# A change to a kernel

A Trainium2 kernel in raw Bass. Each change is traced through the code before it is run; then its result is given, and at the end why.

## The inputs

From the reference program:

~~~python
D_MODEL = 1024
BATCH = 1
SEQ = 128
DEPTH = 2
DEC_BATCH = 1
DEC_SEQ = 256
PAST_LEN = 128
GRID_W = 64
A_HEADS = 4
A_DH = 64
A_DV = 128
B_HEADS = 8
B_DH = 64
NA_ROWS = 8
NA_COLS = 16
C_HEADS = 4
C_DK = 64
C_DV = 128
RET_CHUNK = 128
N_BRANCH = 3
N_EXPERTS = 16
EXPERT_FF = 1024
EC_FACTOR = 2
ROPE_BASE = 10000.0
EPS = 1e-6
Q_BLOCK = 128
NEG_INF = -1e30
A_QK = A_HEADS * 2 * A_DH
A_V = A_HEADS * A_DV
B_W = B_HEADS * B_DH
C_QK = C_HEADS * C_DK
C_V = C_HEADS * C_DV
D_IN = 2 * A_QK + A_V + 3 * B_W + 2 * C_QK + 2 * C_V + N_BRANCH * D_MODEL
kernel_name = 'hybrid_diffusion_trunk_step'
~~~

The reference program's inputs, by name, type and shape:

~~~text
x_prompt: float32 [1, 128, 1024]
x_sample: float32 [1, 256, 1024]
cache_a_k: float32 [1, 2, 128, 4, 2, 64]
cache_a_v: float32 [1, 2, 128, 4, 128]
cache_b_k: float32 [1, 2, 128, 8, 64]
cache_b_v: float32 [1, 2, 128, 8, 64]
state_c_fwd: float32 [1, 2, 4, 64, 128]
state_c_bwd: float32 [1, 2, 4, 64, 128]
c: float32 [1, 1024]
c_ctx: float32 [1024]
w_mod: float32 [2, 1024, 6144]
b_mod: float32 [2, 6144]
norm_mix: float32 [2, 1024]
norm_ffn: float32 [2, 1024]
w_in: float32 [2, 1024, 7680]
diff_lambda: float32 [2, 4, 64]
diff_norm: float32 [2, 512]
na_rpb: float32 [2, 8, 15, 31]
ret_decay: float32 [2, 2, 4]
ret_norm: float32 [2, 512]
w_proj_a: float32 [2, 512, 1024]
w_proj_b: float32 [2, 512, 1024]
w_proj_c: float32 [2, 512, 1024]
w_out: float32 [2, 1024, 1024]
w_router: float32 [2, 1024, 16]
w_exp_gate: float32 [2, 16, 1024, 1024]
w_exp_up: float32 [2, 16, 1024, 1024]
w_exp_down: float32 [2, 16, 1024, 1024]
norm_final: float32 [1024]
~~~

## The kernel

This version passes the check below. Parts that the changes do not touch are left out, as marked.

~~~python
import math
from contextlib import ExitStack
import numpy as np
import concourse.bass as bass
from concourse import mybir
F32 = mybir.dt.float32
ALU = mybir.AluOpType
ACT = mybir.ActivationFunctionType
AX_X = mybir.AxisListType.X
P = 128
D = 1024
KD = D // P
NBLK = 3
T = NBLK * P
CTX = slice(0, P)
LAT = slice(P, T)
DEPTH = 2
GRID_W = 64
# ... lines 19 to 22 left out
NE = 16
CAP_CTX = 2 * P // NE
CAP_LAT = 2 * (T - P) // NE
# ... lines 26 to 36 left out
EXPERT_BUFFERS = 9
CHAIN_MODS = 3
ADDED = {(0, 0): 4, (0, 1): 7, (1, 0): 4, (1, 1): 7, (2, 0): 4}
# ... lines 40 to 68 left out
    row = (tok // GRID_W).astype(np.float32)[:, None] * freqs
# ... lines 70 to 90 left out
    layer = np.zeros((DEPTH, 2), np.float32)
    for l in range(DEPTH):
        lam_init = 0.8 - 0.6 * math.exp(-0.3 * l)
        layer[l] = lam_init, 1.0 - lam_init
    return t, layer
def build(nc, x_in, cvec, cache_kT, cache_v, state_in_dram, w_mod, layer_vectors, layer_scalars,
# ... lines 97 to 101 left out
    with ctx:
# ... lines 103 to 139 left out
        decay_t = sb("decay_t", [P, 4, 8])
# ... lines 141 to 152 left out
        ident = c_("ident")
# ... lines 154 to 200 left out
        last_hidT = act.rearrange("p (q h s) -> p q h s", q=4, h=2)
        out_lat = [kc_cols[:, half * SLAB:(half + 1) * SLAB] for half in range(2)]
# ... lines 203 to 212 stand in the diff
        TR = [4, 7]
        O = [5, 6]
        X_BANKS = S + Z + O
        XG = [Z[0], Z[1], O[0], O[1]]
        LAST_BANKS = [S[1], TR[0]]
        SC = [Z[0], Z[1], O[0], O[1]]
        def sem(name, per_layer=0):
            s = ctx.enter_context(nc.semaphore(name))
            counts.append((s, per_layer))
            return s
        counts = []
        def from_layer(layer):
            def at(s, n):
                return layer * [k for other, k in counts if other is s][0] + n
            return at
        slab_in = [sem(f"slab_in{i}") for i in range(RING)]
# ... lines 229 to 234 stand in the diff
        rows_in = sem("rows_in")
        x_loaded = sem("x_loaded")
# ... lines 237 to 244 left out
        z_full = sem("z_full")
        z_read = sem("z_read")
# ... lines 247 to 253 stand in the diff
        state_in = sem("state_in", 16)
        bias_in = sem("bias_in", 32)
# ... lines 256 to 266 left out
        sq_added = sem("sq_added")
        sq_summed = sem("sq_summed")
        def added_by(l, mixer):
            return sum(n for norm, n in ADDED.items() if norm < (l, mixer))
        def summed_by(l, mixer):
            return sum(KD - n for norm, n in ADDED.items() if norm < (l, mixer))
# ... lines 273 to 325 left out
        lgT_full = sem("lgT_full", 1)
        lgT_read = sem("lgT_read", 2)
        lg_full = sem("lg_full", 1)
        lg_max = sem("lg_max", 1)
# ... lines 330 to 336 stand in the diff
        hr_ev = sem("hr_ev", 2 * NBLK)
        rows_zero = sem("rows_zero", 1)
        ctx_zero = sem("ctx_zero", 2)
        cg_exp = sem("cg_exp", 1)
# ... lines 341 to 358 left out
        V, A_, G, M = nc.vector, nc.scalar, nc.gpsimd, nc.tensor
        def chain(eng, s):
            n = 0
            def then(ins):
                nonlocal n
                n += 1
                ins.then_inc(s, 1)
                eng.wait_ge(s, n)
            return then
        def transpose(out, in_):
            n = in_.shape[0]
            return M.matmul(out, in_, ident[0:n, 0:n], start=True, stop=True, is_transpose=True)
# ... lines 371 to 384 left out
        CHAIN = [[(0, 10), (1, 0), (1, 2)], [(1, 10), (1, 11)]]
# ... lines 386 to 392 left out
        def b_fill(l):
            m = DENSE_MODS[l]
            steps = [[("norm", l, t), ("z", l, 22 + t)] for t in range(4)] + [[("z", l, 26)], [("z", l, 27)]]
# ... lines 396 to 404 left out
        def chain_fill(l):
            m = CHAIN[l]
            steps = [("mod",) + m[0], ("mod",) + m[1], ("modT",) + m[0]]
# ... lines 408 to 410 left out
        CHAIN_FILL = [chain_fill(l) for l in range(DEPTH)]
# ... lines 412 to 454 left out
        def expert_buffers(l):
            r = [ring_of(l, x) for x in FREED_LAST]
            assert sorted(r) == list(range(RING))
            return [dense_1, dense_2, wide_1, ring_slab(r[0]), dense_0, ring_slab(r[1]), ring_slab(r[2]), ring_slab(r[3]), wide_0]
# ... lines 459 to 465 stand in the diff
        decay_cols = decays[:].rearrange("p c t -> p (c t)")
        SPARE_BLOCKS = ([kc_cols[:, n * SLAB:(n + 1) * SLAB] for n in range(2)] + [decay_cols[:, n * SLAB:(n + 1) * SLAB] for n in range(2)]
                        + [hid] + [const[:, CONST_HEAD + n * SLAB:CONST_HEAD + (n + 1) * SLAB] for n in range(3)])
        def expert_landed(l, i):
            return 16 * (l * OF_BUFFER[i % EXPERT_BUFFERS] + i // EXPERT_BUFFERS + 1)
        def last_in_buffer(b):
            return max(i for i in range(len(IN_PLACES)) if i % EXPERT_BUFFERS == b)
        LAST_DOWN = ((NE - 1, 4), (NE - 1, 5))
        assert EXPERT_ORDER[-2:] == list(LAST_DOWN)
        def whole_slab(x):
            return x.rearrange("p k n -> p (k n)").rearrange("p (k n) -> p k n", k=KD)
        def expert_used(l, i):
            e, s = IN_PLACES[i]
# ... lines 479 to 486 left out
        def wait_slab_free(eng, l, n):
            at = from_layer(l)
            kind, j = SLABS[l][n]
            if kind == "mod":
                eng.wait_ge(z_full, f_of("mod", l, j) + 1)
            elif kind == "w_in" and j < 9:
                last_group = max(g for g, (slab, _, _) in enumerate(Z_GROUPS) if slab == j)
                eng.wait_ge(z_full, f_of("z", l, last_group) + 1)
# ... lines 495 to 500 left out
        with nc.Block() as block:
            @block.sync
            def _(sp):
                def load_half(layer, n, part):
                    to, of = slab_into(layer, n), slab_source(layer, n)
                    half = to.shape[1] // 2
                    rows = slice(half * part, half * (part + 1))
                    sp.dma_start(to[:, rows], of[:, rows]).then_inc((slab_in, slab_rest)[part][n % RING], 16)
# ... lines 509 to 522 left out
                for layer in range(DEPTH):
                    at = from_layer(layer)
                    def load_expert(i):
                        e, s = IN_PLACES[i]
                        w = (w_gate, w_up, w_down)[s // 2]
                        sp.dma_start(BUFFERS[layer][i % EXPERT_BUFFERS], w[layer, e, s % 2]).then_inc(expert_in[i % EXPERT_BUFFERS], 16)
# ... lines 529 to 539 left out
                    def load_last(i):
                        part = i - (len(IN_PLACES) - 2)
                        for half in range(2):
                            rows = slice(half * KD // 2, (half + 1) * KD // 2)
                            signal = (expert_in[i % EXPERT_BUFFERS], last_rest[part])[half]
                            sp.dma_start(whole_slab(BUFFERS[layer][i % EXPERT_BUFFERS])[:, rows], whole_slab(w_down[layer, NE - 1, part])[:, rows]).then_inc(signal, 16)
                    EARLY = 3
                    def buffer_free(i):
                        if i < EARLY:
                            sp.wait_ge(c_done, at(c_done, HEADS_C))
                            sp.wait_ge(ko_st, at(ko_st, 32))
                            sp.wait_ge(v_stored, at(v_stored, 32))
                        elif i == 4:
                            sp.wait_ge(br_full, at(br_full, 3 * KD))
                        elif i == 8:
                            sp.wait_ge(w_full, at(w_full, KD))
                            sp.wait_ge(stored, at(stored, 32))
                        else:
                            wait_slab_free(sp, layer, SLABS[layer].index(FREED_LAST[(3, 5, 6, 7).index(i)]))
                    after_first = len(FIRST_SLABS[layer])
                    early_at = [SLABS[layer].index(x) for x in (("w_in", 13), ("branch", 2), ("w_in", 14))]
                    for n in range(after_first if layer == 0 else 0, len(SLABS[layer])):
# ... lines 562 to 577 left out
                        if n in early_at:
                            buffer_free(early_at.index(n))
# ... lines 580 to 584 left out
                            sp.wait_ge(signal, count)
                        load_slab(layer, n)
                    for c, (l, j) in enumerate(CHAIN[layer]):
# ... lines 588 to 593 stand in the diff
                    w = (w_gate, w_up, w_down)[s // 2][layer, e, s % 2]
                    sp.wait_ge(w_full, at(w_full, KD - 2))
# ... lines 596 to 602 stand in the diff
                        elif i < EXPERT_BUFFERS:
                            buffer_free(i)
                        else:
                            signal, count = expert_used(layer, i - EXPERT_BUFFERS)
                            sp.wait_ge(signal, count)
                        if i >= len(IN_PLACES) - 2:
# ... lines 609 to 618 left out
            def _(pool):
                link = chain(pool, pool_link)
                def add_squares(layer, mixer):
                    at = from_layer(layer)
                    pool.wait_ge(sq_ready, at(sq_ready, mixer * KD + 2))
                    G.tensor_tensor(sum_sq, squared[0], squared[1], ALU.add).then_inc(sq_added, 2)
                    for k in range(2, ADDED[layer, mixer]):
                        pool.wait_ge(sq_added, added_by(layer, mixer) + k)
                        pool.wait_ge(sq_ready, at(sq_ready, mixer * KD + k + 1))
                        G.tensor_tensor(sum_sq, sum_sq, squared[k % 4], ALU.add).then_inc(sq_added, 1)
                add_squares(0, 0)
                for layer in range(DEPTH):
# ... lines 631 to 636 left out
                    G.tensor_tensor(in_decay[:], in_decay[:], bwd_decay[:], ALU.add).then_inc(in_decay_ready, 1)
                    pool.wait_ge(bias_in, at(bias_in, 32))
                    for b in bias:
                        rows = b.rearrange("p h (r c) -> p (h r) c", c=GRID_W)
                        G.tensor_tensor(rows, rows, c_("window").unsqueeze(1).to_broadcast([P, 32, GRID_W]), ALU.add).then_inc(bias_ready, 1)
                    pool.wait_ge(cg_exp, at(cg_exp, 1))
                    G.tensor_scalar(cg_sig, cg_sig, 1.0, None, ALU.add).then_inc(cg_one, 1)
# ... lines 644 to 648 left out
                    for rows in out_ctx:
                        G.memset(rows, 0.0).then_inc(ctx_zero, 1)
                    add_squares(layer + 1, 0)
            @block.tensor
            def _(pe):
                def norm_part(bank, mixer, k, of_layer=None):
                    l = layer if of_layer is None else of_layer
                    added = ADDED[l, mixer]
                    pe.wait_ge(sq_ready, from_layer(l)(sq_ready, mixer * KD + k + 1))
                    M.matmul(psum[:, bank, 0:T], ones, squared[k % 4], start=k == added and k < KD - 1, stop=k == KD - 1).then_inc(sq_summed, 1)
                def norm_added(bank, mixer, of_layer=None):
                    l = layer if of_layer is None else of_layer
                    added = ADDED[l, mixer]
                    pe.wait_ge(sq_added, added_by(l, mixer) + added)
                    M.matmul(psum[:, bank, 0:T], ones, sum_sq, start=added == KD - 1, stop=False)
                def norm_sum(bank, mixer, of_layer=None):
                    l = layer if of_layer is None else of_layer
                    for k in range(ADDED[l, mixer], KD - 1):
                        norm_part(bank, mixer, k, of_layer)
                    norm_added(bank, mixer, of_layer)
                    norm_part(bank, mixer, KD - 1, of_layer)
                pe.wait_ge(c_ready, 1)
                pe.wait_ge(head_in, 16)
                for layer in range(DEPTH):
# ... lines 673 to 682 left out
                            pe.wait_ge(z_read, f - 1)
                        return filler_bank(f)
# ... lines 685 to 691 stand in the diff
                            pe.wait_ge(chain_in[c], 16 * (layer + 1))
                            w = whole_slab(BUFFERS[layer][CHAIN_AT[c]])
                        else:
                            n = SLABS[l].index(("mod", j))
# ... lines 696 to 707 stand in the diff
                        for c in range(4):
                            last = transpose(psum[:, filler_bank(f), c * P:(c + 1) * P], mod_rows(l, j)[:, c * P:(c + 1) * P])
                        last.then_inc(z_full, 1)
                    def z_first_half(g):
# ... lines 712 to 714 left out
                        for k in range(KD // 2):
                            if g == 0:
                                chunk_ready_wait(pe, layer, k)
                            M.matmul(psum[:, filler_bank(f_of("z", layer, g)), 0:T], ring[:, n % RING, k, g * P:(g + 1) * P], hT[:, k, :],
                                     start=k == 0, stop=False)
                    def z_group(l, g):
# ... lines 721 to 726 left out
                        cols = slice(j * P, (j + 1) * P)
                        begun = g < BEGUN[l]
                        for k in range(KD // 2 if begun else 0, KD):
# ... lines 730 to 733 left out
                            if kind == "T":
                                last = M.matmul(psum[:, bank, 0:T], ring[:, n % RING, k, cols], hT[:, k, :], start=k == 0, stop=k == KD - 1)
                            else:
                                last = M.matmul(psum[:, bank, :], hT[:, k, cols], ring[:, n % RING, k, :], start=k == 0, stop=k == KD - 1)
                        last.then_inc(z_full, 1)
                    def a_norm(l, t):
                        f = f_of("norm", l, t)
                        pe.wait_ge(a_sq, at(a_sq, t + 1))
                        M.matmul(psum[:, bank_free(f), 0:T], ones, square[:, t % 2, :], start=True, stop=True).then_inc(z_full, 1)
                    def fill(step):
                        for kind, l, i in step:
                            {"mod": mod_slab, "modT": mod_transposed, "z": z_group, "norm": a_norm}[kind](l, i)
# ... lines 746 to 767 left out
                    def scores(n):
# ... lines 769 to 774 left out
                        halves = [(i, slice(64 * i, 64 * i + 64)) for i in range(2)]
# ... lines 776 to 888 left out
                    def c_mean(h):
# ... lines 890 to 894 left out
                        M.matmul(psum[:, TR[0], 0:T], ones, c_raw[:, h % 2, :], start=True, stop=True).then_inc(cmean_full, 1)
                    def c_var(h):
# ... lines 897 to 899 left out
                        M.matmul(psum[:, TR[1], 0:T], ones, square[:, h % 2, :], start=True, stop=True).then_inc(cvar_full, 1)
# ... lines 901 to 926 left out
                    def router_part(chunks):
                        pe.wait_ge(w_read, at(w_read, chunks[-1] + 1))
                        for g, cols in enumerate((CTX, LAT)):
                            for k in chunks:
                                q = k % 4
                                last = M.matmul(psum[32 * q:32 * q + 32, (O[0], TR[1])[g], cols], router_scaled[:, g, k, :], xT[:, k, cols], start=k < 4, stop=k >= 4)
                        return last
                    for j in range(KD):
# ... lines 935 to 942 left out
                        for k in range(KD):
                            if j == 0:
                                pe.wait_ge(br_read, at(br_read, 2 * KD + k + 1))
                            last = M.matmul(psum[:, S[j % 2], 0:T], w_halves[:, j % 4 // 2, k, (j % 2) * P:(j % 2 + 1) * P], merged[:, k, :],
                                            start=k == 0, stop=k == KD - 1)
                        last.then_inc(w_full, 1)
                        if j == 1:
# ... lines 950 to 952 left out
                            for k in range(KD):
                                q = k % 4
                                last = M.matmul(psum[32 * q:32 * q + 32, O[0], 0:2], w_r[:, k, :], modT_all[:, layer, 24 + k, :], start=k < 4, stop=k >= 4)
                            last.then_inc(shift_full, 1)
                        if j == 5:
                            pe.wait_ge(router_ready, at(router_ready, 2))
# ... lines 959 to 975 stand in the diff
                    last.then_inc(lg_full, 1)
                    pe.wait_ge(rs_ready, at(rs_ready, 2))
                    for b in range(NBLK):
                        last = M.matmul(psum[:, TR[0], 2 * b:2 * b + 2], rs[:, b * P:(b + 1) * P], ident[:, 0:2], start=True, stop=True)
                    last.then_inc(rs_col_full, 1)
# ... lines 981 to 988 stand in the diff
                        x_transposed(n)
                    pe.wait_ge(hr_ev, at(hr_ev, 4))
# ... lines 991 to 999 stand in the diff
                    else:
                        keep_busy(3)
                    def gather(quad):
                        pe.wait_ge(pick_ready, at(pick_ready, quad + 1))
                        if quad == 0:
                            pe.wait_ge(z_read, f_of(*CHAIN_FILL[layer][EARLY_CHAIN[layer] - 1]) + 1)
# ... lines 1006 to 1009 left out
                        for half in range(2):
                            chunks = range(4 * half, 4 * half + 4)
                            for k in chunks:
                                for b in (1, 2):
                                    last = M.matmul(psum[:, XG[half], (k % 4) * P:(k % 4 + 1) * P], x_rows[:, b, k * P:(k + 1) * P],
                                                    pick[:, b].rearrange("p e s -> p (e s)"), start=b == 1, stop=b == 2)
                            last.then_inc(xg_full, 1)
                            for k in chunks:
                                last = M.matmul(psum[:, XG[2 + half], (k % 4) * HALF:(k % 4 + 1) * HALF], x_rows[:, 0, k * P:(k + 1) * P],
                                                pick[:, 0, :, 0:CAP_CTX], start=True, stop=True)
                            last.then_inc(xg_full, 1)
                    def product(expert, s0, bank, signal, lhsT, between=None):
                        for s in (s0, s0 + 1):
# ... lines 1023 to 1027 left out
                            else:
                                i = IN_PLACES.index((expert, s))
                                w = BUFFERS[layer][i % EXPERT_BUFFERS]
# ... lines 1031 to 1036 stand in the diff
                            for kk in range(KD // 2):
                                k = (s % 2) * (KD // 2) + kk
                                for half in range(2):
                                    last = M.matmul(psum[HALF * half:HALF * (half + 1), bank, :], lhsT(k),
                                                    SPARE_BLOCKS[2 * kk + half] if spare else w[:, kk, half * SLAB:(half + 1) * SLAB], start=k == 0, stop=k == KD - 1)
# ... lines 1042 to 1057 left out
                    def hidden_transposed(expert):
# ... lines 1059 to 1061 left out
                        for q in range(4):
                            last = transpose(psum[:, TR[0], q * P:(q + 1) * P], hid[:, q * P:(q + 1) * P])
# ... lines 1064 to 1071 left out
                    def last_down_product():
                        pe.wait_ge(ht_read, at(ht_read, NE))
                        for part in range(2):
                            i = IN_PLACES.index(LAST_DOWN[part])
                            w = whole_slab(BUFFERS[layer][i % EXPERT_BUFFERS])
                            pe.wait_ge(expert_in[i % EXPERT_BUFFERS], expert_landed(layer, i))
# ... lines 1078 to 1091 left out
                    def scatter(quad):
# ... lines 1093 to 1098 left out
                        for n in range(KD):
# ... lines 1100 to 1106 left out
                            M.matmul(psum[:, SC[n % 4], LAT], out_lat[n // 4][:, cols], pick_gT[:, LAT], start=True, stop=True).then_inc(sc_full, 1)
# ... lines 1108 to 1130 left out
            def _(sc):
                link = chain(sc, act_link)
                def squares(layer, mixer):
                    at = from_layer(layer)
                    first = mixer * KD
                    for k in range(KD):
# ... lines 1137 to 1140 left out
                        if k >= 4:
                            sc.wait_ge(sq_added, added_by(layer, mixer) + max(2, k - 3))
# ... lines 1143 to 1151 left out
                for layer in range(DEPTH):
                    at = from_layer(layer)
                    modT, scale_mix, scale_ffn = modT_all[:, layer], scale_mix_all[:, layer], scale_ffn_all[:, layer]
                    def inverse_rms(bank, n):
                        sc.wait_ge(sq_summed, summed_by(layer, n - 1) + KD - ADDED[layer, n - 1])
# ... lines 1157 to 1166 left out
                    def read_mod(l, j):
                        f = f_of("mod", l, j)
                        sc.wait_ge(z_full, f + 1)
# ... lines 1170 to 1174 left out
                    def read_modT(l, j):
                        f = f_of("modT", l, j)
                        sc.wait_ge(z_full, f + 1)
# ... lines 1178 to 1180 left out
                    def read_z(l, g):
                        slab, j, kind = Z_GROUPS[g]
                        f = f_of("z", l, g)
                        sc.wait_ge(z_full, f + 1)
# ... lines 1185 to 1191 left out
                    def read_norm(l, t):
                        f = f_of("norm", l, t)
                        sc.wait_ge(z_full, f + 1)
# ... lines 1195 to 1216 left out
                    def decay_logs():
# ... lines 1218 to 1221 left out
                        A_.activation(decay_t[:, 2], decay_t[:, 1], ACT.Ln, bias=c_("one")).then_inc(ln_ready, 1)
# ... lines 1223 to 1251 left out
                    sc.dma_start(new_ak[layer], zT[:, AK:AK + 4, CTX]).then_inc(ko_st, 16)
# ... lines 1253 to 1266 left out
                    def read_pT(n):
# ... lines 1268 to 1271 left out
                        A_.activation(probsT[:, n % 2, 0, 0:keys], psum[:, TR[0], 0:keys], ACT.Copy).then_inc(pT_act, 1)
# ... lines 1273 to 1301 left out
                    sc.dma_start(new_bk[layer], zT[:, BK:BK + 4, CTX]).then_inc(ko_st, 16)
# ... lines 1303 to 1307 left out
                    A_.activation(ctx_state.rearrange("p d c e -> p (d c e)"), psum[:, TR[0], :], ACT.Copy).then_inc(st_ev, 1)
# ... lines 1309 to 1311 left out
                    for m in range(3 * KD):
# ... lines 1313 to 1316 left out
                        if 3 <= m <= HEADS_C + 2:
# ... lines 1318 to 1321 left out
                            A_.activation(c_rs[:, h % 2, :], psum[:, TR[1], 0:T], ACT.Ln, scale=1.0 / P, bias=c_("eps")).then_inc(crs, 1)
# ... lines 1323 to 1338 left out
                    A_.activation(aff, aff, ACT.Exp).then_inc(lg_exp, 1)
                    sc.wait_ge(rs_col_full, at(rs_col_full, 1))
                    A_.activation(rs_columns, psum[:, TR[0], 0:6], ACT.Copy).then_inc(rs_col_read, 1)
# ... lines 1342 to 1369 left out
                    for e in range(NE):
# ... lines 1371 to 1376 left out
                        if e + 1 < NE:
                            sc.wait_ge(ht_full, at(ht_full, e + 1))
                            A_.activation(hidT.rearrange("p q h s -> p (q h s)"), psum[:, TR[0], :], ACT.Copy).then_inc(ht_read, 1)
                        if e + 2 == NE:
                            sc.wait_ge(ht_full, at(ht_full, NE))
                            A_.activation(act, psum[:, TR[0], :], ACT.Copy).then_inc(ht_read, 1)
# ... lines 1383 to 1387 left out
                        for half in range(2):
                            last = A_.activation(out_lat[half][SLOTS * nth:SLOTS * (nth + 1)], psum[HALF * half:HALF * half + CAP_LAT, TR[1], :], ACT.Copy)
                        last.then_inc(down_act, 1)
                    for part in range(2):
                        sc.wait_ge(down_full, at(down_full, 2 * NE - 1 + part))
                        for side in range(2):
                            cols = slice(side * SLAB // 2, (side + 1) * SLAB // 2)
                            last = A_.activation(out_lat[part][SLOTS * (QUAD - 1):SLOTS * QUAD, cols],
                                                 psum[HALF * side:HALF * side + CAP_LAT, LAST_BANKS[part], 0:SLAB // 2], ACT.Copy)
# ... lines 1397 to 1401 left out
                link(A_.activation(rs[:], psum[:, TR[0], 0:T], ACT.Ln, scale=1.0 / D, bias=c_("eps")))
                A_.activation(rs[:], rs[:], ACT.Exp, scale=-0.5).then_inc(rs_ready, 1)
# ... lines 1404 to 1410 stand in the diff
                    cols = slice(4 * first, 4 * (last + 1))
                    n = 4 * (last + 1 - first)
                    of = mod_columns[:, 32 * first:32 * (last + 1)].rearrange("p (c q g) -> p c g q", q=4, g=2)
                    then(V.reduce_sum(modT_all[:, l, cols, :], of, axis=AX_X))
                    then(V.tensor_tensor(modT_all[:, l, cols, :], modT_all[:, l, cols, :],
                                         vecT_all[:, l, cols].unsqueeze(2).to_broadcast([P, n, 2]), ALU.add))
                def finish_first(l, part):
                    finish_mods(l, part, part)
                    finish_mods(l, 2 + part, 2 + part)
                    finish_scale(l, scale_mix_all, slice(8 + 4 * part, 12 + 4 * part), slice(48 + 4 * part, 52 + 4 * part),
                                 slice(4 * part, 4 * part + 4)).then_inc(mod1_ready, 1)
                def finish_scale(l, out, rows, gain, chunks=slice(0, KD)):
                    n = chunks.stop - chunks.start
                    return V.scalar_tensor_tensor(out=out[:, l, chunks], in0=modT_all[:, l, rows, :], scalar=1.0,
                                                  in1=vecT_all[:, l, gain].unsqueeze(2).to_broadcast([P, n, 2]), op0=ALU.add, op1=ALU.mult)
                dve.wait_ge(head_in, 16)
                dve.wait_ge(x_loaded, 16)
                for layer in range(DEPTH):
                    at = from_layer(layer)
                    modT, scale_mix, scale_ffn, vecT = modT_all[:, layer], scale_mix_all[:, layer], scale_ffn_all[:, layer], vecT_all[:, layer]
                    def normed():
                        dve.wait_ge(rs_ready, at(rs_ready, 1))
                        def modulated(chunks):
                            for k in chunks:
                                dve.wait_ge(norm_mul, at(norm_mul, k + 1))
                                for g, cols in enumerate((CTX, LAT)):
                                    last = V.tensor_scalar(hT[:, k, cols], hT[:, k, cols], scale_mix[:, k, g:g + 1], modT[:, k, g:g + 1],
                                                           ALU.mult, ALU.add)
# ... lines 1439 to 1452 left out
                    def decays():
# ... lines 1454 to 1460 left out
                        V.tensor_tensor(decay_t[:, 0], decay, decay_t[:, 3], ALU.max).then_inc(abs_ready, 1)
# ... lines 1462 to 1467 left out
                        V.tensor_tensor(decay, decay_t[:, 3], decay_t[:, 2], ALU.subtract).then_inc(decay_ready, 1)
                        dve.wait_ge(decay_ready, at(decay_ready, 1))
                    for c in range(8):
# ... lines 1471 to 1475 left out
                        for q in range(4):
                            quadrant, other = slice(32 * q, 32 * q + 32), slice(32 * (q ^ 1), 32 * (q ^ 1) + 32)
                            V.tensor_tensor(tmp[other, c % 2, 0:2 * P], zT[quadrant, ROTATED[c], LAT], c_("sin")[quadrant], ALU.mult).then_inc(rope_part, 1)
                        dve.wait_ge(rope_part, at(rope_part, 4 * c + 4))
                        then(V.tensor_tensor(zT[:, ROTATED[c], LAT], zT[:, ROTATED[c], LAT], c_("cos"), ALU.mult))
                        V.tensor_tensor(zT[:, ROTATED[c], LAT], zT[:, ROTATED[c], LAT], tmp[:, c % 2, 0:2 * P], ALU.add).then_inc(rope_done, 1)
# ... lines 1482 to 1501 left out
                    def normalise(n):
# ... lines 1503 to 1507 left out
                        if mixer == 0:
                            then(V.tensor_tensor(small[:, n % 2, 6:7], small[:, n % 2, 5:6], lamb[:, 5:6], ALU.mult))
                            then(V.tensor_scalar(p1, p1, small[:, n % 2, 6:7], None, ALU.mult))
                            V.scalar_tensor_tensor(out=p0, in0=p0, scalar=small[:, n % 2, 4:5], in1=p1, op0=ALU.mult, op1=ALU.add).then_inc(p_ready, 1)
# ... lines 1512 to 1517 left out
                    for t in range(A_STEPS):
# ... lines 1519 to 1521 left out
                        if 1 <= t <= UNITS:
# ... lines 1523 to 1526 left out
                            V.tensor_copy(probsT[:, n % 2, 1, 0:keys], psum[:, TR[1], 0:keys]).then_inc(pT_dve, 1)
# ... lines 1528 to 1535 left out
                    for kind, (b, d) in enumerate(((0, 0), (0, 1), (1, 0), (2, 1))):
                        rows = psum[:, S[b // 2], (b % 2) * 2 * P:(b % 2 + 1) * 2 * P].rearrange("p (h e) -> p h e", h=4)
# ... lines 1538 to 1547 left out
                    for d in range(2):
                        for c in range(2):
                            V.scalar_tensor_tensor(out=state1[:, d, c, :], in0=state0[:, d, c, :], scalar=chunk_decay[:, d, c:c + 1],
                                                   in1=psum[:, TR[1], d * 2 * P + c * P:d * 2 * P + (c + 1) * P],
                                                   op0=ALU.mult, op1=ALU.add).then_inc(st1_ready, 1)
                    finish_mods(layer, 4, 9)
                    finish_scale(layer, scale_ffn_all, slice(32, 40), slice(56, 64)).then_inc(mod2_ready, 1)
                    dve.wait_ge(mod2_ready, at(mod2_ready, 1))
                    for m in range(3 * KD):
# ... lines 1557 to 1570 left out
                        if 2 <= m <= HEADS_C + 1:
                            h = m - 2
                            dve.wait_ge(cmean_full, at(cmean_full, h + 1))
                            V.scalar_tensor_tensor(out=c_raw[:, h % 2, :], in0=psum[:, TR[0], 0:T], scalar=-1.0 / P, in1=c_raw[:, h % 2, :],
                                                   op0=ALU.mult, op1=ALU.add).then_inc(ccen, 1)
# ... lines 1576 to 1583 left out
                        then(V.tensor_scalar(g, g, 1.0, None, ALU.add))
                        then(V.reciprocal(g, g))
# ... lines 1586 to 1588 left out
                        else:
                            then(V.tensor_tensor(g, g, psum[:, Z[0], 0:T], ALU.mult))
                            V.tensor_tensor(merged[:, j, :], merged[:, j, :], g, ALU.add).then_inc(br_read, 1)
# ... lines 1592 to 1594 left out
                    for j in range(KD):
# ... lines 1596 to 1603 left out
                        dve.wait_ge(w_full, at(w_full, j + 1))
                        for g, cols in enumerate((CTX, LAT)):
                            last = V.scalar_tensor_tensor(out=xT[:, j, cols], in0=psum[:, S[j % 2], cols], scalar=modT[:, 16 + j, g:g + 1],
# ... lines 1607 to 1612 stand in the diff
                    V.tensor_tensor(tmp[:, 1, LAT], psum[:, TR[1], LAT], rs[:, LAT], ALU.mult).then_inc(lgT_read, 1)
                    dve.wait_ge(lg_full, at(lg_full, 1))
                    logits = psum[:, O[1], 0:NBLK * NE].rearrange("p (b e) -> p b e", b=NBLK)
                    per_block = small[:].rearrange("p a b -> p (a b)")
                    wide = [P, NBLK, NE]
                    then(V.reduce_max(per_block[:, 0:3], logits, axis=AX_X))
                    V.tensor_tensor(aff, logits, per_block[:, 0:3].unsqueeze(2).to_broadcast(wide), ALU.subtract).then_inc(lg_max, 1)
                    dve.wait_ge(lg_exp, at(lg_exp, 1))
                    then(V.reduce_sum(per_block[:, 4:7], aff, axis=AX_X))
# ... lines 1622 to 1654 stand in the diff
                    dve.wait_ge(rows_zero, at(rows_zero, 1))
                    def choose(quad):
                        experts = slice(QUAD * quad, QUAD * (quad + 1))
                        shape = [P, NBLK, QUAD, SLOTS]
                        if quad:
                            dve.wait_ge(xg_full, at(xg_full, 4 * quad))
                            dve.wait_ge(pgT_full, at(pgT_full, quad))
                        V.tensor_tensor(pick, c_("slot").unsqueeze(1).unsqueeze(1).to_broadcast(shape),
                                        slot_of[:, :, experts].unsqueeze(3).to_broadcast(shape), ALU.is_equal).then_inc(pick_ready, 1)
                        dve.wait_ge(pick_ready, at(pick_ready, quad + 1))
                        V.tensor_tensor(pick_g, pick, aff[:, :, experts].unsqueeze(3).to_broadcast(shape), ALU.mult).then_inc(pick_g_ready, 1)
                    def read_gathered(quad):
                        for part in range(2):
                            dve.wait_ge(xg_full, at(xg_full, 4 * quad + 2 * part + 2))
                            for q in range(4):
                                k = 4 * part + q
                                last = V.tensor_scalar(xgT_by_slot[:, QUAD * k:QUAD * (k + 1), CAP_LAT:ROWS],
                                                       psum[:, XG[2 + part], q * HALF:(q + 1) * HALF].rearrange("p (e s) -> p e s", s=CAP_CTX),
                                                       scale_ffn[:, k, 0:1], modT[:, 24 + k, 0:1], ALU.mult, ALU.add)
# ... lines 1674 to 1680 left out
                    def residual(quad):
                        for n in range(KD):
                            dve.wait_ge(sc_full, at(sc_full, KD * quad + n + 1))
                            for g, cols in enumerate((CTX, LAT)):
# ... lines 1685 to 1738 left out
def kernel(**inputs):
# ... lines 1740 to 1763 left out
    def slabs(w, n):
        d, rows, cols = w.shape
# ... lines 1766 to 1768 left out
    def down_slabs(w):
        rows = _np.array(expert_slabs(w))
        columns = w[:, NE - 1].reshape(DEPTH, KD, P, 2, SLAB).transpose(0, 3, 2, 1, 4)
# ... lines 1772 to 1774 left out
        columns = w.reshape(DEPTH, KD, P, 2, 2, SLAB // 2).transpose(0, 3, 2, 4, 1, 5)
# ... lines 1776 to 1815 left out
~~~

## The check

Each version is built for the chip and then run in the instruction-level simulator with its race detector on. The run must end, and the outputs must be finite and agree with the reference within bounds. A version can fail by a data race, a semaphore race, a deadlock, NaN or inf, wrong values, a read of memory that it has not written, or a refusal by the build. The simulator fills memory that was never written with NaN and refuses most reads of bytes that still belong to an earlier tile.

## Change 1, to the kernel above

~~~diff
--- before.py
+++ after.py
@@ -203,10 +203,11 @@
         out_ctx = [flat(q_decay), flat(in_decay)]
         aff = routing[:, 0:NBLK * NE].rearrange("p (b e) -> p b e", b=NBLK)
         slot_of = routing[:, NBLK * NE:2 * NBLK * NE].rearrange("p (b e) -> p b e", b=NBLK)
-        best = decay_t[:].rearrange("p a h -> p (a h)")[:, 0:16]
+        best = decay_t[:].rearrange("p a h -> p (a h)")[:, 0:8]
         left = square[:, 0, :]
         chosen = square[:, 1, :]
         place = tmp[:, 0, :]
+        LAT_ROWS, CTX_ROWS = slice(0, NE), slice(32, 32 + NE)
         psum = ctx.enter_context(nc.psum_tensor("psum", [P, 8, SLAB], F32))
         Z = [0, 1]
         S = [2, 3]
@@ -229,6 +230,7 @@
         slab_rest = [sem(f"slab_rest{i}") for i in range(RING)]
         spare_in = sem("spare_in", 64)
         split_in = sem("split_in", 16)
+        quarter_in = sem("quarter_in", 16)
         expert_in = [sem(f"expert_in{i}") for i in range(EXPERT_BUFFERS)]
         last_rest = [sem(f"last_rest{i}", 16) for i in range(2)]
         chain_in = [sem(f"chain_in{i}") for i in range(CHAIN_MODS)]
@@ -247,7 +249,6 @@
         y_ready = sem("y_ready")
         y_act = sem("y_act")
         y_dve = sem("y_dve")
-        top_link = [sem("top_link_ctx"), sem("top_link_lat")]
         router_in = sem("router_in", 16)
         keys_in = sem("keys_in", 16)
         values_in = sem("values_in", 16)
@@ -330,7 +331,7 @@
         lg_exp = sem("lg_exp", 1)
         aff_ready = sem("aff_ready", 1)
         affT_full = sem("affT_full", 1)
-        slots_ready = sem("slots_ready", 2)
+        slots_ready = sem("slots_ready", 1)
         slots_tr = sem("slots_tr", 1)
         slots_ev = sem("slots_ev", 1)
         hr_tr = sem("hr_tr", 2 * NBLK)
@@ -459,7 +460,7 @@
         BUFFERS = [expert_buffers(l) for l in range(DEPTH)]
         def ring_position(l, r):
             return (3, 5, 6, 7)[[ring_of(l, x) for x in FREED_LAST].index(r)]
-        SPLIT = 7
+        SPLIT, QUARTER = 7, 8
         CHAIN_AT = [3, 4, 5, 6, 7, 8]
         IN_PLACES = [x for i, x in enumerate(EXPERT_ORDER) if i != SPARE]
         OF_BUFFER = [len([i for i in range(len(IN_PLACES)) if i % EXPERT_BUFFERS == b]) for b in range(EXPERT_BUFFERS)]
@@ -588,6 +589,9 @@
                         buffer_free(CHAIN_AT[c])
                         sp.dma_start(whole_slab(BUFFERS[layer][CHAIN_AT[c]]), w_mod[l, j]).then_inc(chain_in[c], 16)
                     load_spare()
+                    e, s = IN_PLACES[QUARTER]
+                    quarter_w = (w_gate, w_up, w_down)[s // 2][layer, e, s % 2]
+                    sp.dma_start(BUFFERS[layer][QUARTER][:, 3:4], quarter_w[:, 3:4]).then_inc(quarter_in, 16)
                     buffer_free(SPLIT - 1)
                     load_expert(SPLIT - 1)
                     e, s = IN_PLACES[SPLIT]
@@ -596,7 +600,9 @@
                     sp.dma_start(BUFFERS[layer][SPLIT][:, 0:2], w[:, 0:2]).then_inc(split_in, 16)
                     buffer_free(SPLIT)
                     sp.dma_start(BUFFERS[layer][SPLIT][:, 2:4], w[:, 2:4]).then_inc(expert_in[SPLIT], 16)
-                    for i in [8, 3, 4, 5] + list(range(EXPERT_BUFFERS, len(IN_PLACES))):
+                    buffer_free(QUARTER)
+                    sp.dma_start(BUFFERS[layer][QUARTER][:, 0:3], quarter_w[:, 0:3]).then_inc(expert_in[QUARTER], 16)
+                    for i in [3, 4, 5] + list(range(EXPERT_BUFFERS, len(IN_PLACES))):
                         if i in CHAIN_AT[0:len(CHAIN[layer])]:
                             l, j = CHAIN[layer][CHAIN_AT.index(i)]
                             sp.wait_ge(z_full, f_of("mod", l, j) + 1)
@@ -685,7 +691,7 @@
                     def keep_busy(times):
                         for _ in range(times):
                             M.matmul(psum[:, S[0], 0:P], ident, ones, start=True, stop=True)
-                    def mod_slab(l, j):
+                    def mod_slab(l, j, halves=(0, 1)):
                         f = f_of("mod", l, j)
                         if (l, j) in CHAIN[layer]:
                             c = CHAIN[layer].index((l, j))
@@ -696,12 +702,13 @@
                             slab_here(n, l)
                             w = ring[:, n % RING]
                         bank = bank_free(f)
-                        for half in range(2):
+                        for half in halves:
                             for q in range(4):
                                 k = 4 * half + q
                                 last = M.matmul(psum[32 * q:32 * q + 32, bank, :], silu_c[:, k, :], w[:, k, :],
                                                 start=half == 0, stop=half == 1)
-                        last.then_inc(z_full, 1)
+                        if halves[-1]:
+                            last.then_inc(z_full, 1)
                     def mod_transposed(l, j):
                         f = f_of("modT", l, j)
                         pe.wait_ge(z_read, max(f_of("mod", l, j) + 1, f - 1))
@@ -959,17 +966,17 @@
                             pe.wait_ge(shift_read, at(shift_read, 1))
                             router_part(range(4))
                     norm_added(TR[0], 1)
+                    mod_slab(*CHAIN[layer][0], (0,))
+                    norm_part(TR[0], 1, KD - 1)
+                    router_part(range(4, KD)).then_inc(lgT_full, 1)
                     pe.wait_ge(shift_ready, at(shift_ready, 3))
                     M.matmul(psum[:, O[1], 0:NBLK * NE], ones, router_shift.rearrange("p g e -> p (g e)"), start=True, stop=False)
-                    router_part(range(4, KD - 1))
-                    norm_part(TR[0], 1, KD - 1)
-                    router_part(range(KD - 1, KD)).then_inc(lgT_full, 1)
                     def x_transposed(n):
                         b, half = divmod(n, 2)
                         for q in range(4):
                             last = transpose(psum[:, X_BANKS[n], q * P:(q + 1) * P], xT[:, 4 * half + q, b * P:(b + 1) * P])
                         last.then_inc(hr_tr, 1)
-                    fill(CHAIN_FILL[layer][0:1])
+                    mod_slab(*CHAIN[layer][0], (1,))
                     pe.wait_ge(lgT_read, at(lgT_read, 2))
                     for b in range(NBLK):
                         last = M.matmul(psum[:, O[1], b * NE:(b + 1) * NE], tmp[:, 1, b * P:(b + 1) * P], c_("gather_experts"), start=False, stop=b == NBLK - 1)
@@ -981,8 +988,9 @@
                     x_transposed(0)
                     x_transposed(1)
                     pe.wait_ge(aff_ready, at(aff_ready, 1))
-                    for b in range(NBLK):
-                        last = transpose(psum[0:NE, TR[1], b * P:(b + 1) * P], aff[:, b, :])
+                    M.matmul(psum[CTX_ROWS, TR[1], 0:P], aff[:, 0, :], ident, start=True, stop=True)
+                    for b in range(1, NBLK):
+                        last = transpose(psum[LAT_ROWS, TR[1], (b - 1) * P:b * P], aff[:, b, :])
                     last.then_inc(affT_full, 1)
                     pe.wait_ge(z_read, f_of(*CHAIN_FILL[layer][0]) + 1)
                     for n in range(2, 2 * NBLK):
@@ -991,9 +999,10 @@
                     fill(CHAIN_FILL[layer][1:EARLY_CHAIN[layer]])
                     pe.wait_ge(hr_ev, at(hr_ev, 2 * NBLK))
                     keep_busy((0, 8)[layer])
-                    pe.wait_ge(slots_ready, at(slots_ready, 2))
-                    for b in range(NBLK):
-                        last = transpose(psum[:, TR[0], b * NE:(b + 1) * NE], place[0:NE, b * P:(b + 1) * P])
+                    pe.wait_ge(slots_ready, at(slots_ready, 1))
+                    M.matmul(psum[:, TR[0], 0:NE], place[CTX_ROWS, 0:P], ident[CTX_ROWS, CTX_ROWS], start=True, stop=True, is_transpose=True)
+                    for b in range(1, NBLK):
+                        last = transpose(psum[:, TR[0], b * NE:(b + 1) * NE], place[LAT_ROWS, (b - 1) * P:b * P])
                     last.then_inc(slots_tr, 1)
                     if layer == 0:
                         fill(CHAIN_FILL[layer][EARLY_CHAIN[layer]:])
@@ -1031,6 +1040,8 @@
                                 pe.wait_ge(expert_in[i % EXPERT_BUFFERS], expert_landed(layer, i))
                                 if i == SPLIT:
                                     pe.wait_ge(split_in, at(split_in, 16))
+                                if i == QUARTER:
+                                    pe.wait_ge(quarter_in, at(quarter_in, 16))
                             if expert % QUAD == 0 and s < 2:
                                 pe.wait_ge(xg_act, at(xg_act, 2 * (expert // QUAD) + s + 1))
                                 pe.wait_ge(xg_dve, at(xg_dve, 2 * (expert // QUAD) + s + 1))
@@ -1404,7 +1415,6 @@
             @block.vector
             def _(dve):
                 then = chain(dve, dve_link)
-                steps = [0, 0]
                 def finish_mods(l, first, last):
                     dve.wait_ge(vec_in, 16)
                     dve.wait_ge(z_read, f_of("modT", l, last) + 1)
@@ -1607,6 +1617,8 @@
                                                           in1=xT[:, j, cols], op0=ALU.mult, op1=ALU.add)
                         last.then_inc(w_read, 1)
                     dve.wait_ge(w_read, at(w_read, KD))
+                    dve.wait_ge(sq_added, added_by(layer, 1) + ADDED[layer, 1])
+                    V.memset(left[0:CTX_ROWS.stop, 0:2 * P], -1.0)
                     dve.wait_ge(rs_ready, at(rs_ready, 2))
                     dve.wait_ge(lgT_full, at(lgT_full, 1))
                     V.tensor_tensor(tmp[:, 1, CTX], psum[:, O[0], CTX], rs[:, CTX], ALU.mult).then_inc(lgT_read, 1)
@@ -1622,33 +1634,16 @@
                     then(V.reciprocal(per_block[:, 8:11], per_block[:, 4:7]))
                     V.tensor_tensor(aff, aff, per_block[:, 8:11].unsqueeze(2).to_broadcast(wide), ALU.mult).then_inc(aff_ready, 1)
                     dve.wait_ge(affT_full, at(affT_full, 1))
-                    rows = slice(0, NE)
-                    then(V.tensor_copy(left[rows], psum[rows, TR[1], 0:T]))
-                    parts = ((CTX, CAP_CTX), (LAT, CAP_LAT))
-                    def then_of(part, ins):
-                        steps[part] += 1
-                        ins.then_inc(top_link[part], 1)
-                    def wait_for(part):
-                        if steps[part]:
-                            dve.wait_ge(top_link[part], steps[part])
+                    then(V.tensor_copy(left[LAT_ROWS, 0:2 * P], psum[LAT_ROWS, TR[1], 0:2 * P]))
+                    then(V.tensor_copy(left[CTX_ROWS, 0:P], psum[CTX_ROWS, TR[1], 0:P]))
                     for r in range(CAP_LAT // 8):
-                        for part, (cols, cap) in enumerate(parts):
-                            if r < cap // 8:
-                                wait_for(part)
-                                then_of(part, V.max(best[rows, 8 * part:8 * part + 8], left[rows, cols]))
-                        for part, (cols, cap) in enumerate(parts):
-                            if r < cap // 8:
-                                wait_for(part)
-                                then_of(part, V.match_replace(left[rows, cols], best[rows, 8 * part:8 * part + 8], left[rows, cols], -1.0))
-                    for part, (cols, cap) in enumerate(parts):
-                        wait_for(part)
-                        then_of(part, V.tensor_scalar(chosen[rows, cols], left[rows, cols], 0.0, None, ALU.is_lt))
-                    for part, (cols, cap) in enumerate(parts):
-                        wait_for(part)
-                        then_of(part, V.tensor_tensor_scan(place[rows, cols], chosen[rows, cols], chosen[rows, cols], 0.0, ALU.add, ALU.max))
-                    for part, (cols, cap) in enumerate(parts):
-                        wait_for(part)
-                        V.tensor_tensor(place[rows, cols], place[rows, cols], chosen[rows, cols], ALU.mult).then_inc(slots_ready, 1)
+                        rows = slice(0, CTX_ROWS.stop) if r < CAP_CTX // 8 else LAT_ROWS
+                        then(V.max(best[rows], left[rows, 0:2 * P]))
+                        then(V.match_replace(left[rows, 0:2 * P], best[rows], left[rows, 0:2 * P], -1.0))
+                    rows = slice(0, CTX_ROWS.stop)
+                    then(V.tensor_scalar(chosen[rows, 0:2 * P], left[rows, 0:2 * P], 0.0, None, ALU.is_lt))
+                    then(V.tensor_tensor_scan(place[rows, 0:2 * P], chosen[rows, 0:2 * P], chosen[rows, 0:2 * P], 0.0, ALU.add, ALU.max))
+                    V.tensor_tensor(place[rows, 0:2 * P], place[rows, 0:2 * P], chosen[rows, 0:2 * P], ALU.mult).then_inc(slots_ready, 1)
                     dve.wait_ge(slots_tr, at(slots_tr, 1))
                     V.tensor_copy(slot_of, psum[:, TR[0], 0:NBLK * NE].rearrange("p (b e) -> p b e", b=NBLK)).then_inc(slots_ev, 1)
                     dve.wait_ge(slots_ev, at(slots_ev, 1))
~~~

### Trace

1. The diff in order:
   - `best` narrows to 8 columns. `LAT_ROWS` is 0:16 and `CTX_ROWS` is 32:48.
   - `quarter_in` is new (16 per layer). `top_link` goes. `slots_ready` becomes 1 per layer. `QUARTER = 8`.
   - SP: block 3 of `BUFFERS[layer][8]` (`wide_0`) is fetched early, and blocks 0:3 after `buffer_free(8)`. Index 8 leaves the later list.
   - PE: `mod_slab` takes `halves`. The first half moves between `norm_added` and `norm_part`, and the second stays at the old fill. The `O[1]` shift product moves after `lgT_full`.
   - PE: context affinities go to `psum[32:48, TR[1], 0:128]` and latent to `psum[0:16, TR[1], 0:256]`. The way back reads `place` at partitions 32:48 and 0:16 into `TR[0]`.
   - `product` waits on `quarter_in` for i == 8.
   - DVE: `left[0:48, 0:256]` is filled with -1.0 early. One selection over 48 rows replaces two interleaved ones.

2. Split load counts. `expert_in[8]` still gets one +16 for i = 8, from the 0:3 piece. `quarter_in` gets +16 per layer from its own DMA. `product` waits `expert_landed(layer, 8)`, then `at(quarter_in, 16)`, which is 16 and then 32. Each DMA has its own semaphore, so one DMA's partial increments cannot fill the other's count. Later users of buffer 8 start at i = 17 and wait for `expert_used(layer, 8)`, which follows both waits. The layer 1 quarter load follows layer 0's loads on SP. The counts close.

3. Are the bytes of `wide_0[:, 3:4]` free that early? A buffer has four blocks of 1024 floats, so block 3 is floats 3072:4096. `buffer_free(8)` waits `w_full` KD and `stored` 32. The `w_full` wait protects what the output products read: `w_halves` and `merged`.
   - `w_halves` is 2 × 8 × 256 = 4096 floats. The SPLIT code frees blocks 0:2 of buffer 7 at `w_full` KD-2. Products j = 4, 5 use half 0 and j = 6, 7 use half 1, so this fits `w_halves` lying in buffer 7.
   - `merged` is 8 × 384 = 3072 floats, exactly blocks 0:3. That fits the cut at 3.

   The allocation lines and the source behind `stored` are left out, so the layout is an inference. Whether `stored` covers block 3 cannot be read either. No printed line shows a conflict, and the risk stays on the list.

4. Split modulation product. `CHAIN[0][0] = (0, 10)`. With `halves=(0,)`, k = 0..3 runs with `start=True` into quadrants q = 0..3, and `halves[-1]` is 0, so nothing is incremented. With `halves=(1,)`, k = 4..7 runs with `start=False`, and the last matmul increments `z_full`. SP reuses the buffer on `z_full` >= f + 1, after both halves.
   - Does a `start=True` clear the open sums in between? The matmuls between go to `TR[0]` (norm), `O[0]` and `TR[1]` (router) and `O[1]` (shift). The old fill sat inside the open `O[1]` group and beside the DVE reads of `O[0]` and `TR[1]`. The unchanged wait on `CHAIN_FILL[layer][0]` stands before x transposes 2..5, whose banks are `Z + O`. That points to a Z bank, which nothing in between touches. `filler_bank` is left out.

5. Could the earlier half deadlock? It needs `chain_in[0]`, a DMA behind `buffer_free(3)`, a slab release. The chain DMAs stand before `load_spare` and the quarter load on SP. No printed wait in front of them needs `lgT_full`. `bank_free(f)` waits an older `z_read`. It closes on the printed lines.

6. Router reorder. `router_part(range(4, KD))` waits `w_read` 8 and uses q = 0..3 with `start=False`, adding to k = 0..3. Its last matmul signals `lgT_full`. PE completes matmuls in order, so the norm sum and both router banks are done. The shift product opens `O[1]` with `start=True`, and the three gather products follow after `lgT_read`. `lg_full` covers both.

7. Early memset of `left`, which is `square[:, 0, :]`. Who may still read it? The new wait is `added_by(layer, 1) + ADDED[layer, 1]`: for layer 0, 4 + 7 = 11. Pool gives 4 for norm (0, 0), then 2 + 5 = 7, so 11 is reached. PE needs the same value for `norm_added`, so no new cycle appears.
   - If `squared[0]` shares these bytes, its uses are k = 0 and k = 4, both added by Pool before 11. PE reads only `squared[3]` (k = 7) and `sum_sq`. The definitions of `squared` and `sum_sq` are left out. The wait fits the first aliasing and would not protect `sum_sq`.

8. Does the memset land before the copies over it? It has no increment, but later DVE instructions do (`lgT_read`, `lg_max`, the links), and DVE waits on several of them before `affT_full`. The Trainium skill calls DVE's queue strict FIFO, so a finished later instruction implies a finished memset.

9. Selection by hand. `CAP_CTX` is 16 and `CAP_LAT` is 32. Rounds 0 and 1 use rows 0:48, and rounds 2 and 3 use rows 0:16. Context rows are marked 16 times and latent rows 32 times.
   - Rows 16:32 hold -1 throughout, and replacing -1 by -1 changes nothing. Context columns 128:256 hold -1, which cannot beat a positive softmax value.
   - `chosen` is 1 in that padding, but the context scan runs left to right, so columns 0:128 are unaffected. PE reads only `place[32:48, 0:128]`.
   - Each step before the final product uses `then`, so read-after-write on DVE is waited. All two-input instructions start both inputs at partition 0. `best` is 8 wide, as `max` needs.
   - Every byte of rows 0:48, columns 0:256 is written before it is read.

10. Transpose in. The context matmul has lhsT `aff[:, 0, :]` (128 × 16) and rhs `ident` (128 × 128), giving 16 × 128 at partition 32, a legal column tile. Its value is aff times one plus zeros. Latent b = 1, 2 go to quadrant 0 columns 0:256. Quadrants 0 and 1 have separate written bits. The earlier DVE read of `TR[1]` is closed by `lgT_read` 2. DVE copies PSUM 32:48 to SBUF 32:48 and waits `affT_full`.

11. Transpose out. `place[32:48, 0:128]` with `ident[32:48, 32:48]` has both operands at partition 32, K = 16, giving 128 × 16 in `TR[0]` columns 0:16. Then two transposes come from partition 0 into columns 16:48. Are these different row tiles into one bank? They are: row tile 32, then row tile 0, same bank and quadrants, nothing between them. The Trainium skill (the PSUM page) says different row tiles may not write one bank at the same time and that software must order them; on silicon this can raise a collision. Whether the simulator treats two PE instructions in queue order as a conflict is not shown. The bytes are disjoint and matmuls complete in program order, so values are right. This stays an open exposure to B.

12. `slots_ready`: one increment per layer, and the only printed wait asks `at(slots_ready, 1)`, which is 1 and then 2. No printed line uses `top_link` any more.

13. Weighing. Counts, values, shapes and initialisation close. Three race exposures remain: the two row tiles in `TR[0]`, block 3 of `wide_0`, and the aliasing behind the early memset. None is certain from printed lines. The cut at exactly 3072 floats and the added `sq_added` wait fit the sizes. The riskiest new access is the write of `wide_0[:, 3:4]`, closed only by the inferred 3072-float extent of `merged`. The forecast is a pass, with a data race as the main alternative.

Verdict before the run: it passes the check (chance of passing: 70 in 100).

### Result

The version failed with a data race.

~~~text
PsumBankConflict: PSUM bank conflict (core 0): PE WRITE(psum) and the earlier PE WRITE(psum) both use PSUM bank 4, partitions 0-31, and nothing orders them: the earlier instruction is PE instruction #1168 and engine PE is only synchronized with PE instructions through #1155. PSUM collision: two Tensor Engine matmuls from different row tiles (stationary operands at SBUF partitions 32 and 0, tiling mode 32x128) write the same PSUM bank quadrant (partitions 0-127 and 0-127) without ordering. The PE array runs different row tiles of one tiling mode concurrently; on trn2 this is NRT error 1004 (PSUM_COLLISION) at 4 or more fp32 columns per matmul and silently wrong sums at 1-2 columns.
Prior Instruction I-2337 :  PE Matmult wait:S[slots_ready]>=1 out=[dt.float32@psum_set+2048:[[4096, 128], [1, 16]]] in=[dt.float32@const_set+61408:[[1918, 16], [1, 16]], dt.float32@tmp_set+24576:[[768, 16], [1, 128]]] start_tensor_calc=True stop_tensor_calc=True is_transpose=True tile_size=(32, 128) tile_position=(32, 0) 
Current Instruction I-2338 :  PE Matmult out=[dt.float32@psum_set+2064:[[4096, 128], [1, 16]]] in=[dt.float32@const_set:[[1918, 16], [1, 16]], dt.float32@tmp_set:[[768, 16], [1, 128]]] start_tensor_calc=True stop_tensor_calc=True is_transpose=True tile_size=(32, 128) tile_position=(0, 0) 
~~~

## Trying a fix

Step 11 found it: bank 4 is `TR[0]`. I-2337 reads `place[CTX_ROWS, 0:P]` at `tmp_set+24576`, partition 32; I-2338 reads partition 0. Both write all 128 partitions. The repair has PE wait for the first matmul's completion before the second; one semaphore does that.

~~~diff
--- before.py
+++ after.py
@@ -333,4 +333,5 @@
         affT_full = sem("affT_full", 1)
         slots_ready = sem("slots_ready", 1)
+        ctx_slots_tr = sem("ctx_slots_tr", 1)
         slots_tr = sem("slots_tr", 1)
         slots_ev = sem("slots_ev", 1)
@@ -1001,5 +1002,6 @@
                     keep_busy((0, 8)[layer])
                     pe.wait_ge(slots_ready, at(slots_ready, 1))
-                    M.matmul(psum[:, TR[0], 0:NE], place[CTX_ROWS, 0:P], ident[CTX_ROWS, CTX_ROWS], start=True, stop=True, is_transpose=True)
+                    M.matmul(psum[:, TR[0], 0:NE], place[CTX_ROWS, 0:P], ident[CTX_ROWS, CTX_ROWS], start=True, stop=True, is_transpose=True).then_inc(ctx_slots_tr, 1)
+                    pe.wait_ge(ctx_slots_tr, at(ctx_slots_tr, 1))
                     for b in range(1, NBLK):
                         last = transpose(psum[:, TR[0], b * NE:(b + 1) * NE], place[LAT_ROWS, (b - 1) * P:b * P])
~~~

The context transpose completes before PE issues the latent ones, which share row tile 0. The count is 1 in layer 0 and 2 in layer 1, and the increment stands before its wait, so no cycle arises. With `top_link` gone, the semaphore total equals that of the passing version. The other new bank writes contract over all 128 partitions. The early quarter load and the memset in layer 1 remain possible hidden races, but a pass is more likely. Chance of passing: 85 in 100.

The patched version passed the check.

The run confirms that the wait on `ctx_slots_tr` closes the conflict, in both layers; the patched version was not run on a chip. It cures the fault rather than quieting the check: PE now holds the first latent transpose until the context one has completed. It gives up the overlap of those two row tiles and spends one semaphore, and keeps the rest of the change. No other printed place shows the same pair.

## Why change 1 failed

The rule that decides the case is in the PSUM page of the Trainium skill: two TensorE writes from different row tiles of one tiling mode into one bank and quadrant must be ordered by software, whatever columns they name. Before the change, all three transposes read `place[0:NE, ...]`, a single row tile, so queue order was enough. A chip would be harmed: the page reports error 1004 for such pairs at four or more fp32 columns.

The trace in hindsight. Step 11 found the exact pair and stated the rule, then set it aside: "The bytes are disjoint and matmuls complete in program order, so values are right." Completion order does not keep two row tiles from writing at the same time, and the collision goes by bank and quadrant, not by byte. Each matmul here writes 16 columns, well over the page's four.

Step 13 then wrote that no exposure was certain, when this one follows from the printed lines and the rule that step 11 had cited. It also ranked the write of `wide_0[:, 3:4]` as the riskiest new access, above the pair that failed.

The two other exposures, the early `wide_0[:, 3:4]` load and the early memset of `left`, were doubts rather than shown faults. Both lines stand unchanged in the patched version, whose run reported nothing there; it was not run on a chip.

To carry over. When a change moves a matmul's operands to another 32-partition start, compare its row tile with those of neighbouring matmuls into the same PSUM bank and quadrant. Different row tiles of one tiling mode that write the same bank and quadrant need a wait or an explicit drain between them or must write elsewhere, for example in separate banks, whatever columns they write.
